# Mixture-of-experts down-projection weights loaded in six larger parts, with transpose strides, landing semaphores and reuse waits reworked to match

A Trainium2 kernel in raw Bass, reviewed for correctness before it was run.

## The reference

~~~python
import math
import jax
import jax.numpy as jnp
from jax import lax
import numpy as np
D_MODEL = 1024
BATCH = 1
SEQ = 256
DEPTH = 2
MEM_LEN = 256
POOL_WIDTH = D_MODEL // 2
POOL_GROUPS = 4
POOL_WINDOWS = (2, 4, 8, 16)
POOL_GROUP_IN = POOL_WIDTH // POOL_GROUPS
POOL_GROUP_OUT = D_MODEL // POOL_GROUPS
CONV_WIDTH = D_MODEL // 2
CONV_KERNEL = 31
IN_COLS = POOL_WIDTH + 2 * CONV_WIDTH + 2 * D_MODEL
N_XHEADS = 4
XHEAD_DIM = D_MODEL // N_XHEADS
D_FF = 2816
N_EXPERTS = 8
TOP_K = 2
N_DENSE = (DEPTH + 1) // 2
N_MOE = DEPTH // 2
EPS = 1e-6
kernel_name = "hybrid_pool_conformer_xattn_moe_trunk"
def rmsnorm(x, g):
    xf = x.astype(jnp.float32)
    y = xf * lax.rsqrt(jnp.mean(xf * xf, axis=-1, keepdims=True) + EPS)
    return (y * g.astype(jnp.float32)).astype(x.dtype)
def layernorm(x, g, b):
    xf = x.astype(jnp.float32)
    mu = jnp.mean(xf, axis=-1, keepdims=True)
    var = jnp.mean(jnp.square(xf - mu), axis=-1, keepdims=True)
    y = (xf - mu) * lax.rsqrt(var + EPS)
    return (y * g.astype(jnp.float32) + b.astype(jnp.float32)).astype(x.dtype)
def causal_multiscale_pool(u, w_pool, pool_scale):
    B, S, _ = u.shape
    ug = u.reshape(B, S, POOL_GROUPS, POOL_GROUP_IN).astype(jnp.float32)
    cs = jnp.cumsum(ug, axis=1)
    t = jnp.arange(1, S + 1, dtype=jnp.float32)
    outs = []
    for g, w in enumerate(POOL_WINDOWS):
        c = cs[:, :, g]
        lag = jnp.pad(c, ((0, 0), (w, 0), (0, 0)))[:, :S]
        cnt = jnp.minimum(t, float(w))[None, :, None]
        outs.append((c - lag) / cnt - ug[:, :, g])
    pooled = jnp.stack(outs, axis=2).astype(u.dtype)
    y = jnp.einsum('bsgc,gcd->bsgd', pooled, w_pool)
    return y.reshape(B, S, D_MODEL) * pool_scale
def conformer_conv(v, w_dw, b_dw, ln_g, ln_b, w_pw):
    a, b = jnp.split(v, 2, axis=-1)
    u = a * jax.nn.sigmoid(b)
    u = lax.conv_general_dilated(
        u, w_dw, window_strides=(1,), padding=[(CONV_KERNEL - 1, 0)],
        dimension_numbers=('NWC', 'WIO', 'NWC'),
        feature_group_count=CONV_WIDTH) + b_dw
    u = jax.nn.silu(layernorm(u, ln_g, ln_b))
    return u @ w_pw
def memory_cross_attention(h, m, w_q, w_kv, w_o):
    B, S, _ = h.shape
    M = m.shape[1]
    q = (h @ w_q).reshape(B, S, N_XHEADS, XHEAD_DIM)
    k, v = jnp.split(m @ w_kv, 2, axis=-1)
    k = k.reshape(B, M, N_XHEADS, XHEAD_DIM)
    v = v.reshape(B, M, N_XHEADS, XHEAD_DIM)
    s = jnp.einsum('bshd,bmhd->bhsm', q, k).astype(jnp.float32) * (XHEAD_DIM ** -0.5)
    p = jax.nn.softmax(s, axis=-1).astype(v.dtype)
    o = jnp.einsum('bhsm,bmhd->bshd', p, v).reshape(B, S, D_MODEL)
    return o @ w_o
def swiglu(h, w_gu, w_down):
    g, u = jnp.split(h @ w_gu, 2, axis=-1)
    return (jax.nn.silu(g) * u) @ w_down
def moe_swiglu(h, w_router, b_router, w_gu, w_down):
    B, S, D = h.shape
    tok = h.reshape(B * S, D)
    logits = tok.astype(jnp.float32) @ w_router.astype(jnp.float32) + b_router.astype(jnp.float32)
    top_v, top_i = lax.top_k(logits, TOP_K)
    gates = jax.nn.softmax(top_v, axis=-1)
    combine = jnp.sum(jax.nn.one_hot(top_i, N_EXPERTS, dtype=jnp.float32) * gates[..., None], axis=1)
    out = jnp.zeros((B * S, D), jnp.float32)
    for e in range(N_EXPERTS):
        out = out + combine[:, e:e + 1] * swiglu(tok, w_gu[e], w_down[e]).astype(jnp.float32)
    return out.reshape(B, S, D).astype(h.dtype)
def setup_inputs(seed: int = 0) -> dict:
    key = jax.random.key(seed)
    ks = iter(jax.random.split(key, 32))
    f32 = jnp.float32
    def w(shape, fan_in):
        return jax.random.normal(next(ks), shape, f32) * (fan_in ** -0.5)
    def gain(shape):
        return 1.0 + 0.01 * jax.random.normal(next(ks), shape, f32)
    def bias(shape):
        return 0.01 * jax.random.normal(next(ks), shape, f32)
    return {
        "x": jax.random.normal(next(ks), (BATCH, SEQ, D_MODEL), f32),
        "mem": jax.random.normal(next(ks), (BATCH, MEM_LEN, D_MODEL), f32),
        "g_mix": gain((DEPTH, D_MODEL)),
        "w_in": w((DEPTH, D_MODEL, IN_COLS), D_MODEL),
        "w_pool": w((DEPTH, POOL_GROUPS, POOL_GROUP_IN, POOL_GROUP_OUT), POOL_GROUP_IN),
        "pool_scale": 1.0 + 0.02 * jax.random.normal(next(ks), (DEPTH, D_MODEL), f32),
        "w_dw": w((DEPTH, CONV_KERNEL, 1, CONV_WIDTH), CONV_KERNEL),
        "b_dw": bias((DEPTH, CONV_WIDTH)),
        "conv_ln_g": gain((DEPTH, CONV_WIDTH)),
        "conv_ln_b": bias((DEPTH, CONV_WIDTH)),
        "w_conv_out": w((DEPTH, CONV_WIDTH, D_MODEL), CONV_WIDTH),
        "w_mix_out": w((DEPTH, D_MODEL, D_MODEL), D_MODEL),
        "g_xattn": gain((DEPTH, D_MODEL)),
        "g_mem": gain((DEPTH, D_MODEL)),
        "w_xq": w((DEPTH, D_MODEL, D_MODEL), D_MODEL),
        "w_xkv": w((DEPTH, D_MODEL, 2 * D_MODEL), D_MODEL),
        "w_xo": w((DEPTH, D_MODEL, D_MODEL), D_MODEL),
        "g_ffn": gain((DEPTH, D_MODEL)),
        "w_ffn_gu": w((N_DENSE, D_MODEL, 2 * D_FF), D_MODEL),
        "w_ffn_down": w((N_DENSE, D_FF, D_MODEL), D_FF),
        "w_router": w((N_MOE, D_MODEL, N_EXPERTS), D_MODEL),
        "b_router": bias((N_MOE, N_EXPERTS)),
        "w_moe_gu": w((N_MOE, N_EXPERTS, D_MODEL, 2 * D_FF), D_MODEL),
        "w_moe_down": w((N_MOE, N_EXPERTS, D_FF, D_MODEL), D_FF),
        "g_final": gain((D_MODEL,)),
    }
def reference(x, mem, g_mix, w_in, w_pool, pool_scale, w_dw, b_dw, conv_ln_g, conv_ln_b,
              w_conv_out, w_mix_out, g_xattn, g_mem, w_xq, w_xkv, w_xo, g_ffn,
              w_ffn_gu, w_ffn_down, w_router, b_router, w_moe_gu, w_moe_down, g_final):
    split_at = [POOL_WIDTH, POOL_WIDTH + 2 * CONV_WIDTH]
    for i in range(DEPTH):
        h = rmsnorm(x, g_mix[i])
        u_pool, v_conv, gate_logits = jnp.split(h @ w_in[i], split_at, axis=-1)
        gate_pool, gate_conv = jnp.split(jax.nn.sigmoid(gate_logits), 2, axis=-1)
        y_pool = causal_multiscale_pool(u_pool, w_pool[i], pool_scale[i])
        y_conv = conformer_conv(v_conv, w_dw[i], b_dw[i], conv_ln_g[i], conv_ln_b[i], w_conv_out[i])
        x = x + (gate_pool * y_pool + gate_conv * y_conv) @ w_mix_out[i]
        h = rmsnorm(x, g_xattn[i])
        m = rmsnorm(mem, g_mem[i])
        x = x + memory_cross_attention(h, m, w_xq[i], w_xkv[i], w_xo[i])
        h = rmsnorm(x, g_ffn[i])
        if i % 2 == 0:
            x = x + swiglu(h, w_ffn_gu[i // 2], w_ffn_down[i // 2])
        else:
            x = x + moe_swiglu(h, w_router[i // 2], b_router[i // 2], w_moe_gu[i // 2], w_moe_down[i // 2])
    return rmsnorm(x, g_final)
_drawn_inputs = setup_inputs
def setup_inputs(seed=0):
    import zlib
    import numpy as np
    out = dict(_drawn_inputs(seed))
    spreads = {}
    factors = {'g_mix': 3.067,
     'conv_ln_g': 6.317,
     'conv_ln_b': 4.026,
     'g_xattn': 8.0,
     'g_mem': 8.0,
     'g_final': 185.002,
     'g_ffn': 8.0,
     'b_router': 64.0}
    for name, (base, spread) in spreads.items():
        noise = np.random.default_rng([zlib.crc32(name.encode()), seed]).standard_normal(out[name].shape)
        drawn = base * np.exp(spread * noise) if base else spread * noise
        out[name] = jnp.asarray(drawn.astype(out[name].dtype))
    for name, factor in factors.items():
        out[name] = (out[name] * factor).astype(out[name].dtype)
    return out
~~~

## The kernel before

This version passed the check below.

Parts that the change does not touch are left out, as marked.

~~~python
import math
from contextlib import ExitStack
import concourse.bass as bass
from concourse import mybir
F32 = mybir.dt.float32
F32R = mybir.dt.float32r
I32 = mybir.dt.int32
ALU = mybir.AluOpType
ACT = mybir.ActivationFunctionType
X_AXIS = mybir.AxisListType.X
P = 128
EPS = 1e-6
UNIT = 2048
RING_A = 4
RING_M = 11
HL = 3
WARM = 7
WARM_UP = (11, 7)
HALF = P // 2
LIGHT = (1, 3, 5, 7)
LOOP_FROM = 6
SEGS = ((0, 512), (512, 512), (1024, 384))
TURN_T = {22: 1, 23: 2, 24: 3, 26: 4, 28: 5}
TURN_ROWS = {27: 0, 29: 1}
GATED_AT = (20, 21, 21, 22, 23, 24)
HT_AT = (21, 22, 24, 26, 28, 30)
ROWS_AT = (28, 30)
# ... lines 28 to 70 left out
def trunk(nc, x, mem, g_mix, w_in, w_pool, pool_scale, w_dw, b_dw, conv_ln_g, conv_ln_b, w_conv_out,
          w_mix_out, g_xattn, g_mem, w_xq, w_xkv, w_xo, g_ffn, w_ffn_gu, w_ffn_down, w_router,
          b_router, w_moe_gu, w_moe_down, g_final, out):
    DEPTH, D = g_mix.shape
    S = x.shape[1]
    KC = D // P
    NT = S // P
    CW = w_dw.shape[3]
    CC = CW // P
    TAPS = w_dw.shape[1]
    PAD = TAPS - 1
    WINDOWS = (2, 4, 8, 16)
    PPAD = max(WINDOWS)
    NH = 4
    HD = D // NH
    FF = w_ffn_down.shape[1]
    FB = 256
    NB = FF // FB
    NE = w_moe_gu.shape[1]
    VROWS = 4 * DEPTH * KC + DEPTH * KC + 3 * DEPTH * CC
    assert (D, S, CW, DEPTH, NE) == (1024, 256, 512, 2, 8) and NB * FB == FF and VROWS <= P
    units = stream_plan(DEPTH, NB)
    NA = len(units)
    index = {u: n for n, u in enumerate(units)}
    NM = 3 * RING_M
    NS = len(SEGS)
    MP = -(-FF // 512)
    MWID = [min(512, FF - 512 * j) for j in range(MP)]
    LAP = [lap_parts(u, FF) for u in range(RING_M)]
    LAST_ROW = [LAP[u][-1][0] for u in range(RING_M)]
# ... lines 101 to 104 left out
    def norm_id(kind, L):
        return {"mix": (0, 4), "mem": (1, 1), "xattn": (2, 5), "ffn": (3, 6), "final": (7, 7)}[kind][L]
    def plan_norm(kind, L, at=(4, 5, 6, 7), pieces=range(4)):
        for b in pieces:
            plan.add(("norm", norm_id(kind, L), b), at[b])
    V_BANK, COUT_BANK, MIX_BANK = (6, 0), 2, (6, 4)
    XT_BANK = (4, 5, 6, 7, 0)
# ... lines 112 to 177 left out
    GATHER_BANK = (1, 6, 7, 4)
# ... lines 179 to 182 left out
    M_BANK = (0, 5, 2, 1, 6, 7)
    ROWS_BANK = (0, 1)
    SC_BANK = (0, 5, 2, 6)
    LIGHT_ROWS = (1, 4)
    LIGHT_G, LIGHT_U = M_BANK[0:NS], M_BANK[3:3 + NS]
# ... lines 188 to 194 left out
    with ExitStack() as ctx:
        def sb(name, shape, dt=F32):
            return ctx.enter_context(nc.sbuf_tensor(name, shape, dt))
        def sem(name):
            return ctx.enter_context(nc.semaphore(name))
        bank = [ctx.enter_context(nc.psum_tensor(f"bank{b}", [P, 512], F32)) for b in range(8)]
        bank_full = [sem(f"bank_full{b}") for b in range(8)]
        def share(*users):
            made = []
            for tensors in users:
                with ExitStack() as scope:
                    made += [scope.enter_context(nc.sbuf_tensor(n, s, d)) for n, s, d in tensors]
# ... lines 207 to 210 left out
        QKV = RING_A * UNIT
# ... lines 212 to 243 left out
        WH = sb("WH", [P, HL, UNIT], F32R)
        WL = sb("WL", [P, HL, UNIT], F32R)
# ... lines 246 to 259 left out
        XH, XF = share([("XH", [P, KC, S], F32R)], [("XF", [P, KC, S], F32)])
# ... lines 261 to 270 left out
        PM = sb("PM", [P, NT, P])
# ... lines 272 to 274 left out
        PT = PTf[:, 0:NT, P:2 * P]
# ... lines 276 to 297 left out
        SEL = chosen[:, :].bitcast(F32).rearrange("p (t e) -> p t e", t=NT)
# ... lines 299 to 303 left out
        KEY, CAP, SLOT, SPILL = LOG[:, 0], LOG[:, 1], L2[:, 0], L2[:, 1]
        ABOVE, FEW, OVER, FINAL = BEATEN[:, 0], BEATEN[:, 1], BEATS[:, 0], BEATS[:, 1]
# ... lines 306 to 316 left out
        xrows = nc.dram_tensor("xrows", [2 * NE * P, D], F32).ap()
# ... lines 318 to 322 left out
        GC = {"mix": 0, "xattn": DEPTH * KC, "mem": 2 * DEPTH * KC, "ffn": 3 * DEPTH * KC}
# ... lines 324 to 367 left out
        y_out, y_stored, early_go, early_in, early_add = (sem(n) for n in (
            "y_evicted", "y_stored", "early_go", "early_in", "early_added"))
        nit_ready, PM_ready, PM0_ready, PT_ready, g_hi, g_lo, out_ready, stored = (
            sem(n) for n in ("nit_ready", "PM_ready", "PM0_ready", "PT_ready", "gather_hi",
                             "gather_lo", "out_ready", "stored"))
        first_half, hi_half, lo_half, gmix_in, first_hi, first_lo = (sem(n) for n in (
            "first_half", "hi_half", "lo_half", "gmix_in", "first_hi", "first_lo"))
        gained, out_scaled = sem("gained"), sem("out_scaled")
        order_ready, first_rows, scatter_done = (sem(n) for n in ("order_ready", "first_rows", "scatter_done"))
        light_used, light_gu, light_y, light_silu, light_h, light_T, light_hT = (sem(n) for n in (
            "light_part_used", "light_gu_done", "light_y_done", "light_silu_done", "light_h_ready",
            "light_hT_turned", "light_hT_ready"))
        part_landed = [sem(f"part_landed{s}") for s in range(RING_M)]
        DOWN_SEM = (0, 1, 2, 8, 3, 4, 5, 9, 6, 7, 10)
        light_rows, PT_turned = sem("light_rows_turned"), sem("PT_turned")
        ROUTE_RANK, ROUTE_DIFF, ROUTE_COUNT, ROUTE_PICK, ROUTE_SORT = 9, 12, 13, 14, 24
        DISPATCH_STEPS = 41
        POOL_STEPS = 2 + 3 * CC
        def full(label):
            b, k = plan.of[label]
            return bank_full[b], k
        def upto(turn, each, first):
            return turn * each + first
        def heavy(turn, each, first):
            if isinstance(turn, int) and turn <= LOOP_FROM:
                return (turn + 1) // 2 * each + first
# ... lines 394 to 428 left out
            moe_used.append(n_used)
        used_per = n_used
        def through(n):
            label = last_result(*units[n])
            return full(label) if label else (unit_used, used_at[n])
        def mthrough(i, turn):
            off, label = i // NM, moe_result(i % NM)
            if label:
                b, k = per.of[label]
                return bank_full[b], heavy(turn, per.used[b], off * per.used[b] + base[b] + k)
            return unit_used, heavy(turn, used_per, off * used_per + used_base + moe_used[i % NM])
        def light_through(stage, k, nth):
            last = k == (10 if stage == 2 else KC - 1)
            if last:
                return (light_y, nth + 1) if stage == 2 else (light_gu, nth * 2 * NS + stage * NS + NS)
            return light_used, nth * 24 + 7 * stage + k + 1
        xn_b = xn[:, :, :].rearrange("p t d -> p (t d)")
        s1 = xn_b[:, 0:W1].rearrange("p (c s) -> p c s", c=CC)
        s2 = xn_b[:, W1:W1 + W2].rearrange("p (c s) -> p c s", c=CC - 1)
        views = ((pu, 0), (s1, 0), (s2, 1), (s1, 0), (s2, 1))
        part = early_h[:, 0:512].rearrange("p (c s) -> p c s", c=2)
        XN = {("mix", 0): 0, ("mem", 0): 1, ("mix", 1): 2, ("ffn", 1): 3}
        def xadd(L, stage, i):
            return 12 * L + {"mix": 0, "xo": 4, "ffn": 8}[stage] + i + 1
        def read(label):
            kind, *r = label
            if kind in ("vec", "vec2"):
                return vec_ready, 1 if kind == "vec" else 4
# ... lines 457 to 467 left out
            L = r[0]
# ... lines 469 to 516 left out
        def gu_src(w, j):
            v = w.rearrange("(k p) (s f) -> p k s f", p=P, s=2)
            return v[:, 4 * (j % 2):4 * (j % 2) + 4, :, (j // 2) * FB:(j // 2) * FB + FB]
        def wdst(kind, slot):
            r = raw[slot]
            if kind in ("a", "b", "pin", "gate", "k", "q"):
# ... lines 523 to 530 left out
        def gathered(b):
            return bank[GATHER_BANK[b]][:, :].rearrange("p (c s) -> p c s", c=2)[:, :, 0:P]
        def heavy_sg(j):
            if j < 4:
                return (sgm, hhm)[j // 2][:, j % 2 * 512:j % 2 * 512 + 512]
            return sg_end[:, (j - 4) * 512:(j - 4) * 512 + MWID[j]]
        def light_sg(j):
            return (sgm[:, 0:512], sgm[:, 512:1024], hhm[:, 0:384])[j]
        def rows_T(b, turn):
# ... lines 540 to 545 left out
        def _(sp):
            sp.dma_start(xs[:, 0, :], x[0].rearrange("(t p) d -> p t d", p=P)[:, 0]).then_inc(x_in[0], 16)
            sp.dma_start(rows[0:DEPTH * KC, 0, :], g_mix.rearrange("l (k p) -> (l k) p", p=P)).then_inc(gmix_in, 16)
            sp.dma_start(wdst("a", 0)[:, 0:4], wsrc(*units[0])[:, 0:4]).then_inc(first_half, 16)
            sp.dma_start(wdst("a", 0)[:, 4:8], wsrc(*units[0])[:, 4:8]).then_inc(raw_landed[0], 16)
            sp.dma_start(wdst("b", 1), wsrc(*units[1])).then_inc(raw_landed[1], 16)
            r = DEPTH * KC
            for src in (g_xattn, g_mem, g_ffn, pool_scale, b_dw, conv_ln_g, conv_ln_b):
# ... lines 554 to 559 left out
            for n, (kind, L, j) in list(enumerate(units))[2:]:
                if n == 3:
                    sp.dma_start(mem_in, mem[0].rearrange("(t p) d -> p t d", p=P)).then_inc(mem_in_s, 16)
                if n >= RING_A:
                    sp.wait_ge(lo_ready, n - RING_A + 1)
                dst, src = wdst(kind, n % RING_A), wsrc(kind, L, j)
                if kind == "gu":
                    for s in range(2):
                        sp.dma_start(dst[:, :, s, :], src[:, :, s, :]).then_inc(raw_landed[n % RING_A], 16)
                else:
                    sp.dma_start(dst, src).then_inc(raw_landed[n % RING_A], 16)
            def load_row(e, stage, r):
                w = w_moe_gu[0].rearrange("e (k p) (s f) -> e k s p f", p=P, s=2)
                src = w[bass.ds(e, 1), r, stage].rearrange("o p f -> (o p) f")
                sp.dma_start(arena[:, r * FF:r * FF + FF], src).then_inc(part_landed[r], 16)
            def load_down(e, u, light):
                half = FF // 2
                if light and u == 10:
                    w = w_moe_down[0].rearrange("e (h f) n -> e f h n", h=2)
                    src = w[bass.ds(e, 1), half - P:half].rearrange("o p h n -> (o p) h n")
                    sp.dma_start(wdst("down", u), src).then_inc(part_landed[DOWN_SEM[u]], 16)
                    return
                f0 = u // 5 * half + u % 5 * 256 if light else u * 256
                src = w_moe_down[0][bass.ds(e, 1), f0:f0 + 256].rearrange("o (p k) n -> (o p) (k n)", k=2)
                sp.dma_start(raw[u], src).then_inc(part_landed[DOWN_SEM[u]], 16)
            def row_end(r):
                return (r * FF + FF - 1) // UNIT
            def down_used(turn, u):
                if isinstance(turn, int) and turn in LIGHT:
                    sp.wait_ge(*light_through(2, u, LIGHT.index(turn)))
                else:
                    sp.wait_ge(lo_ready, heavy(turn, NM, NA + 2 * RING_M + u + 1))
            def load_turn(e, turn, nth=None, last=False, gate_rows=True):
                for r in range(KC):
                    if not gate_rows:
                        continue
                    if isinstance(turn, int):
                        down_used(turn - 1, row_end(r))
                    else:
                        if not last:
                            sp.wait_ge(*light_through(2, row_end(r), LIGHT.index(LOOP_FROM - 1)))
                        sp.wait_ge(lo_ready, heavy(turn, NM, max(NA - RING_M + row_end(r) + 1, LOOP_FROM // 2 * NM)))
                    load_row(e, 0, r)
                for r in range(KC):
                    if nth is None:
                        sp.wait_ge(lo_ready, heavy(turn, NM, NA + row_end(r) + 1))
                    else:
                        sp.wait_ge(*light_through(0, r, nth))
                    load_row(e, 1, r)
                    if r == 4 and gate_rows and not last:
                        load_rows(turn + 1, turn, rows_of(turn + 1))
                for u in range(RING_M):
                    if nth is None:
                        sp.wait_ge(lo_ready, heavy(turn, NM, NA + RING_M + u + 1))
                    else:
                        sp.wait_ge(*light_through(1, LAST_ROW[u], nth))
                    load_down(e, u, nth is not None)
            last_dense = {i: max(n for n in range(NA) if n % RING_A == i) for i in range(RING_A)}
            for r in (0, 3, 1, 2, 4, 5, 6, 7):
                if r < 3:
                    for i in range(r * FF // UNIT, min(RING_A - 1, row_end(r)) + 1):
                        sp.wait_ge(lo_ready, last_dense[i] + 1)
                elif r == 3:
                    sp.wait_ge(s_lo, CC * DEPTH)
                    sp.wait_ge(o_lo, 4 * DEPTH)
                load_row(0, 0, r)
            load_turn(0, 0, gate_rows=False)
            def load_rows(e, turn, count=P):
                sp.wait_ge(g_lo, upto(turn, 2, 4))
                sp.dma_start(xg[0:count], xblock[bass.ds(e, 1), 0:count].rearrange("o p d -> (o p) d")
                             ).then_inc(xg_in, 16)
# ... lines 631 to 645 left out
                m, t = divmod(r, 2)
                sp.wait_ge(out_ready, r)
                sp.dma_start(out[0].rearrange("(t p) d -> p t d", p=P)[:, t, m * 512:m * 512 + 512],
                             xn[:, t, m * 512:m * 512 + 512]).then_inc(stored, 16)
            sp.wait_ge(stored, 4 * 16)
        LANDS = {"gu": 32}
        landed = [0] * RING_A
        dense_landed = []
        for n, (kind, L, j) in enumerate(units):
            landed[n % RING_A] += LANDS.get(kind, 16)
            dense_landed.append(landed[n % RING_A])
        def row_in(stage, r, turn):
            return part_landed[r], upto(turn, 48, 16 * stage + 16)
        def down_in(u, turn):
            s = DOWN_SEM[u]
            return part_landed[s], upto(turn, 48, 48) if s < KC else upto(turn, 16, 16)
        def part_in(i, turn):
            lap, u = divmod(i, RING_M)
            return down_in(u, turn) if lap == 2 else row_in(lap, LAST_ROW[u], turn)
        @block.gpsimd
        def _(pool):
            g = nc.gpsimd
            g.memset(ident[:, :], 0.0).then_inc(c_id0, 1)
            g.memset(upper, 1.0).then_inc(c_id0, 1)
            g.memset(ones, 1.0).then_inc(c_one, 1)
            pool.wait_ge(c_id0, 2)
            g.affine_select(out=ident[:, :], in_=ident[:, :], compare_op=ALU.not_equal, fill=1.0, base=0,
                            pattern=[[-1, P]], channel_multiplier=1).then_inc(c_id, 1)
            g.affine_select(out=upper, in_=upper, compare_op=ALU.is_ge, fill=0.0, base=0,
                            pattern=[[1, P]], channel_multiplier=-1).then_inc(c_id, 1)
            g.iota(iota[:, :], pattern=[[1, P]], base=1, channel_multiplier=0,
# ... lines 677 to 682 left out
            for c, w in enumerate(WINDOWS):
                g.tensor_scalar(m16[:, c, :], m16[:, c, :], float(w), None, ALU.min).then_inc(c_cnt0, 1)
            g.memset(zeros, 0.0).then_inc(zeros_set, 1)
            g.memset(mhalf[:, :], -0.5).then_inc(c_half, 1)
# ... lines 687 to 780 left out
            pool.wait_ge(g_lo, 4)
            g.dma_start(xg[0:HALF], xblock[1, 0:HALF]).then_inc(first_rows, 16)
            pool.wait_ge(gate_pair, 2)
            link(g.tensor_scalar(stored_rows[:, :], cnts[:, 0:1], float(NE * P), float((NE - 1) * P), ALU.mult, ALU.add))
# ... lines 785 to 803 left out
            pool.wait_ge(y_stored, stored_before(turn))
            pool.wait_ge(g_lo, upto(turn, 2, 4))
            pool.sem_inc(early_go, 1)
            pool.wait_ge(xrows_out, 2 * NT * 16)
# ... lines 808 to 813 left out
        def _(act):
            a = nc.scalar
            def hi(n):
# ... lines 817 to 824 left out
                a.activation(WH[:, n % HL, 0:width(n)], s[:, 0:width(n)], ACT.Copy).then_inc(hi_ready, 1)
            def squares(N, src, pieces, ready):
                for i, (m, t) in enumerate(pieces):
                    act.wait_ge(*ready(i, t))
# ... lines 829 to 831 left out
            BY_HALF = [(m, t) for m in range(2) for t in range(NT)]
            BY_TILE = [(m, t) for t in range(NT) for m in range(2)]
            def norm_hi(kind, L, pieces=range(4)):
                N = norm_id(kind, L)
# ... lines 836 to 842 left out
            def mix_hi(L, b):
                N = norm_id("mix", L)
# ... lines 845 to 850 left out
                a.activation(XH[:, 1, :], bk(("chunk1", L))[:, 0:S], ACT.Copy,
                             scale=gcol("mix", L, 1)).then_inc(ht_hi, 1)
            def x_squares(kind, L, stage, m):
                squares(norm_id(kind, L), xs, BY_HALF[2 * m:2 * m + 2],
                        lambda i, t: (x_add, xadd(L, stage, 2 * m + i)))
# ... lines 856 to 888 left out
            act.wait_ge(first_half, 16)
            a.activation(WH[:, 0, 0:1024], raw[0][:, 0:1024], ACT.Copy).then_inc(hi_half, 1)
            act.wait_ge(vec_ready, 1)
            for b in range(4):
                mix_hi(0, b)
                if b == 1:
                    act.wait_ge(raw_landed[0], 16)
                    a.activation(WH[:, 0, 1024:2048], raw[0][:, 1024:2048], ACT.Copy).then_inc(hi_ready, 1)
            act.dma_start(wr[:, :, :], w_router[0].rearrange("(k p) e -> p k e", p=P)).then_inc(router_in, 16)
            hi(1)
            for n, (kind, L, j) in enumerate(units):
# ... lines 900 to 931 left out
                if (kind, L, j) in (("b", 0, 1), ("gu", 0, 5)):
                    ML = 0 if kind == "b" else 1
# ... lines 934 to 1030 left out
                if (kind, L, j) == ("xo", 1, 3):
                    N = norm_id("ffn", 1)
# ... lines 1033 to 1079 left out
            act.sem_inc(y_stored, 16)
            def rows_hi(b, turn, rows_full, whole, half):
                act.wait_ge(*rows_full)
                if half:
# ... lines 1084 to 1089 left out
                if whole:
                    a.activation(XH[:, 4 * b:4 * b + 4, 0:P], rows_T(b, turn), ACT.Copy).then_inc(g_hi, 1)
            def light_scalar(turn, nth, last=False):
                for j in range(NS):
                    act.wait_ge(light_gu, nth * 2 * NS + j + 1)
                    a.activation(light_sg(j), bank[LIGHT_G[j]][:, 0:SEGS[j][1]], ACT.Silu).then_inc(light_silu, 1)
                for j, (o, w) in enumerate(SEGS):
                    act.wait_ge(light_T, nth * NS + j + 1)
                    a.activation(hTf[:, o:o + w], bank[LIGHT_G[j]][:, 0:w], ACT.Copy).then_inc(light_hT, 1)
                if last:
                    act.wait_ge(PT_turned, 1)
# ... lines 1101 to 1105 left out
                act.wait_ge(y_stored, stored_before(turn))
                act.wait_ge(light_y, nth + 1)
                a.activation(ysb[:, 0:512], bank[3][:, :], ACT.Copy).then_inc(y_out, 2)
                if last:
                    return
                act.wait_ge(y_out, upto(turn, 2, 4))
                for m in range(2):
                    act.dma_start(xblock[turn, 0:HALF, m * 512:m * 512 + 512], ysb[m * HALF:m * HALF + HALF, 0:512]
                                  ).then_inc(y_stored, 16)
            def turn_scalar(turn, next_rows):
                def hi_m(i):
                    act.wait_ge(*part_in(i, turn))
                    act.wait_ge(*mthrough(i - HL, turn))
                    a.activation(WH[:, (NA + i) % HL, :], raw[i % RING_M], ACT.Copy).then_inc(hi_ready, 1)
                def silu(j):
                    act.wait_ge(*mfull(("g", j), turn))
                    a.activation(heavy_sg(j), mbk(("g", j))[:, 0:MWID[j]], ACT.Silu).then_inc(silu_done, 1)
                def hT_hi_m(j):
                    act.wait_ge(*mfull(("hT", j), turn))
                    if j >= 2:
                        act.wait_ge(*mthrough(2 * RING_M + 2 * j - 3, turn))
                    o = j % 2 * 512
                    a.activation(hThm[:, o:o + MWID[j]], mbk(("hT", j))[:, 0:MWID[j]], ACT.Copy).then_inc(hT_hi, 1)
                def rows_hi_m(b):
                    rows_hi(b, turn, mfull(("rowsT", b), turn), *next_rows)
# ... lines 1131 to 1146 left out
                for m in range(2):
                    act.wait_ge(*mfull(("y", m), turn))
                    a.activation(ysb[:, m * 512:m * 512 + 512], bank[3 + m][:, :], ACT.Copy).then_inc(y_out, 1)
                act.wait_ge(y_out, upto(turn, 2, 4))
                if isinstance(turn, int) and turn == 0:
                    act.wait_ge(xrows_out, 2 * NT * 16)
# ... lines 1153 to 1161 left out
            with act.Fori(LOOP_FROM, n) as it:
                act.wait_ge(tab_ready, it - (LOOP_FROM - 1))
                a.activation(cnts[:, 3:4], cnts[:, 2:3], ACT.Silu).then_inc(tab_ready, 1)
                turn_scalar(it, (True, True))
# ... lines 1166 to 1175 left out
        def _(dve):
# ... lines 1177 to 1179 left out
            def lo(n):
# ... lines 1181 to 1183 left out
                v.tensor_tensor(WL[:, n % HL, 0:w], s[:, 0:w], WH[:, n % HL, 0:w].bitcast(F32),
                                ALU.subtract).then_inc(lo_ready, 1)
            def lo_expert(i, half):
                if half == 0:
                    dve.wait_ge(hi_ready, NA + i + 1)
                hs = slice(half * 1024, half * 1024 + 1024)
                return v.tensor_tensor(WL[:, (NA + i) % HL, hs], raw[i][:, hs],
                                       WH[:, (NA + i) % HL, hs].bitcast(F32), ALU.subtract)
            def norm_var(N):
                dve.wait_ge(sq_done, 4 * N + 4)
                v.scalar_tensor_tensor(vv[:, N, :], ss[:, N, :, 0], EPS, ss[:, N, :, 1], ALU.add,
                                       ALU.add).then_inc(var_ready, 1)
            def norm_scale(N, src):
                norm_var(N)
                dve.wait_ge(rstd_ready, N + 1)
                for t in range(NT):
                    v.tensor_scalar(xn[:, t], src[:, t], rs[:, N, t:t + 1], None, ALU.mult).then_inc(xn_ready, 1)
            def norm_lo(kind, L, pieces=range(4)):
                N = norm_id(kind, L)
# ... lines 1203 to 1210 left out
            def mix_lo(L, b):
                N = norm_id("mix", L)
# ... lines 1213 to 1221 left out
            def conv_taps(L, count):
                for _ in range(count):
# ... lines 1224 to 1229 left out
                    if k == 0:
                        if c % 2 == 0:
                            dve.wait_ge(cu_ready, 2 * L + half + 1)
                        v.tensor_scalar(acc[:, c, :], cu[:, c, 0:S], tap(L, 0, c), col(BD0, L, CC, c),
                                        ALU.mult, ALU.add).then_inc(conv_step, 1)
# ... lines 1235 to 1238 left out
                    conv_n[0] += 1
            def sum_chunks(src, done_so_far):
                v.tensor_tensor(part, src[:, 0:2, :], src[:, 2:4, :], ALU.add).then_inc(csum, 1)
                dve.wait_ge(csum, done_so_far + 1)
                v.tensor_tensor(part[:, 0, :], part[:, 0, :], part[:, 1, :], ALU.add).then_inc(csum, 1)
# ... lines 1244 to 1310 left out
            for n, (kind, L, j) in enumerate(units):
# ... lines 1312 to 1341 left out
                if (kind, L, j) in (("pin", 0, 0), ("gu", 0, 5)):
                    ML = 0 if kind == "pin" else 1
# ... lines 1344 to 1424 left out
                if (kind, j) == ("q", 1):
                    N = norm_id("xattn", L)
# ... lines 1427 to 1584 left out
            def sort_experts(part):
# ... lines 1586 to 1599 left out
                if part == 3:
# ... lines 1601 to 1603 left out
                    v.tensor_copy(order[:, :], order_f[0:1, :]).then_inc(order_ready, 1)
            def rows_lo(b, turn, whole, half):
                if not whole:
                    return
                dve.wait_ge(g_hi, upto(turn, 2, 4 + b + 1))
                v.tensor_tensor(XL[:, 4 * b:4 * b + 4, 0:P], rows_T(b, turn),
                                XH[:, 4 * b:4 * b + 4, 0:P].bitcast(F32), ALU.subtract).then_inc(g_lo, 1)
            def add_early(p):
# ... lines 1612 to 1618 left out
                v.scalar_tensor_tensor(xs[:, t, ms], early[j][:, ms], early_gate[:, j:j + 1], xs[:, t, ms],
                                       ALU.mult, ALU.add).then_inc(early_add, 1)
            def light_vector(turn, nth, last=False):
                if last:
                    dve.wait_ge(dispatch, DISPATCH_STEPS)
# ... lines 1624 to 1630 left out
                for j, (o, w) in enumerate(SEGS):
                    dve.wait_ge(light_silu, nth * NS + j + 1)
                    dve.wait_ge(light_gu, nth * 2 * NS + NS + j + 1)
                    v.tensor_tensor(light_sg(j), light_sg(j), bank[LIGHT_U[j]][:, 0:w], ALU.mult).then_inc(light_h, 1)
                if not last:
                    for b in range(2):
                        rows_lo(b, turn, True, False)
            def turn_vector(turn, next_rows):
                def lo_m(i):
                    dve.wait_ge(hi_ready, heavy(turn, NM, NA + i + 1))
                    v.tensor_tensor(WL[:, (NA + i) % HL, :], raw[i % RING_M],
                                    WH[:, (NA + i) % HL, :].bitcast(F32), ALU.subtract).then_inc(lo_ready, 1)
                def hT_lo_m(j):
                    o = j % 2 * 512
                    dve.wait_ge(hT_hi, heavy(turn, MP, NB + 1 + j + 1))
                    v.tensor_tensor(hTlm[:, o:o + MWID[j]], mbk(("hT", j))[:, 0:MWID[j]],
                                    hThm[:, o:o + MWID[j]].bitcast(F32), ALU.subtract).then_inc(hT_lo, 1)
                def gated(j):
                    dve.wait_ge(silu_done, heavy(turn, MP, 2 * NB + j + 1))
                    dve.wait_ge(*mfull(("u", j), turn))
                    v.tensor_tensor(heavy_sg(j), heavy_sg(j), mbk(("u", j))[:, 0:MWID[j]], ALU.mult
# ... lines 1652 to 1687 left out
            N = norm_id("final", 0)
# ... lines 1689 to 1701 left out
        def _(pe):
# ... lines 1703 to 1713 left out
            def split(n):
                pe.wait_ge(lo_ready, n + 1)
                return WH[:, n % HL, :], WL[:, n % HL, :]
            def to_feature_major(kind, L, src, ready, pieces=range(4)):
                for b in pieces:
                    label = ("norm", norm_id(kind, L), b)
# ... lines 1720 to 1736 left out
            def norm_T(kind, L):
                to_feature_major(kind, L, xn, lambda t: (xn_ready, 2 * XN[kind, L] + t + 1))
            def x_T(kind, L, stage, m):
                N, pieces = norm_id(kind, L), (2 * m, 2 * m + 1)
                ps = {b: claim(("norm", N, b)) for b in pieces}
                for t in range(NT):
                    pe.wait_ge(x_add, xadd(L, stage, 2 * m + t))
                    for b in pieces:
                        for c in range(2):
# ... lines 1746 to 1761 left out
            def other_vectors():
# ... lines 1763 to 1766 left out
                R = TAPS * CC
                for L in range(DEPTH):
                    te.transpose(ps[:, P + L * R:P + L * R + R], rows[0:R, 1 + L, :], ident[0:R, 0:R])
                done(te.matmul(ps[:, 504:504 + NE], ones[0:1, :], brow[0:1, :], start=True, stop=True), ("vec2",))
            def feature_major(n, label, right_h, right_l, k_chunks, cols, ready=None):
                wh, wl = split(n)
                wh = wh.rearrange("p (k n) -> p k n", k=k_chunks)
# ... lines 1774 to 1798 left out
            def first_unit(n, L):
# ... lines 1800 to 1802 left out
                for k in range(KC):
                    if k % 4 == 0:
                        pe.wait_ge(*((lo_half, 1) if k + n == 0 else (lo_ready, n + 1)))
                    pe.wait_ge(*((ht_lo, 4 * norm_id("mix", L) + k // 2 + 1) if k else (first_lo, L + 1)))
                    for ct in range(2):
# ... lines 1808 to 2118 left out
            def claim_m(label, turn):
# ... lines 2120 to 2122 left out
                if back and isinstance(turn, int) and turn == 0:
                    pe.wait_ge(*read(plan.last[per.of[label][0]]))
                else:
                    pe.wait_ge(*mread(prev, back, turn))
# ... lines 2127 to 2129 left out
            def rows_m(b, turn, ps):
                if isinstance(turn, int) and turn == 0:
                    pe.wait_ge(first_rows, 16)
                else:
                    pe.wait_ge(xg_in, upto(turn, 16, 0))
                for c in range(4):
                    ins = te.transpose(ps[:, c * P:c * P + P], xg[:, (4 * b + c) * P:(4 * b + c) * P + P],
                                       ident[:, :])
                return ins
            def light_tensor(turn, nth, last=False):
                def both(outs, lefts, rights, start, stop):
                    for r in range(2):
                        ins = te.matmul(outs[r * HALF:r * HALF + HALF], lefts, rights[r], start=start, stop=stop)
                    return ins
                for stage, banks in enumerate((LIGHT_G, LIGHT_U)):
                    for r in range(KC):
                        if stage == 0 and r in (0, 4):
                            pe.wait_ge(g_lo, upto(turn, 2, 3 + r // 4))
                        pe.wait_ge(*row_in(stage, r, turn))
                        for j, (o, w) in enumerate(SEGS):
                            at = r * FF + o
                            ins = both(bank[banks[j]][:, 0:w], XF[:, r, P:P + HALF],
                                       (arena[:, at:at + w], arena[:, at + FF // 2:at + FF // 2 + w]), r == 0, r == KC - 1)
                            if r == KC - 1:
                                ins.then_inc(light_gu, 1)
                        if r < KC - 1:
                            ins.then_inc(light_used, 1)
                for j, (o, w) in enumerate(SEGS):
                    pe.wait_ge(light_h, nth * NS + j + 1)
                    for c in range(w // P):
                        f = c // 2 * 2 * P
                        cols = light_sg(j)[:, f + c % 2:f + 2 * P:2] if 4 * j + c < 10 else light_sg(j)[:, f:f + P]
                        ins = te.transpose(bank[LIGHT_G[j]][:, c * P:c * P + P], cols, ident[:, :])
                    ins.then_inc(light_T, 1)
                pe.wait_ge(y_out, upto(turn, 2, 2))
                for u in range(11):
                    if u in (0, 2, 4):
                        pe.wait_ge(light_hT, nth * NS + u // 2 + 1)
                    pe.wait_ge(*down_in(u, turn))
                    w = raw[u]
                    for k in range(2):
                        o = (2 * (u % 5) + k) * P + u // 5 * HALF if u < 10 else 10 * P + k * HALF
                        ins = both(bank[3], hTf[:, o:o + HALF],
                                   (w[:, k * 1024:k * 1024 + 512], w[:, k * 1024 + 512:k * 1024 + 1024]),
                                   (u, k) == (0, 0), (u, k) == (10, 1))
                    ins.then_inc(light_y if u == 10 else light_used, 1)
                    if u in (5, 7) and not last:
                        b = u // 2 - 2
                        rows_m(b, turn, bank[LIGHT_ROWS[b]]).then_inc(light_rows, 1)
                    if u == 7 and last:
                        pe.wait_ge(PM_ready, 1)
                        for t in range(NT):
                            ins = te.transpose(bank[LIGHT_ROWS[0]][:, t * P:t * P + P], PM[:, t, :], ident[:, :])
                        ins.then_inc(PT_turned, 1)
            def turn_tensor(turn, first=False):
                def hT_m(j):
                    pe.wait_ge(h_ready, heavy(turn, MP, 2 * NB + j + 1))
                    ps = claim_m(("hT", j), turn)
                    for c in range(MWID[j] // P):
                        f = c // 2 * 2 * P
                        ins = te.transpose(ps[:, c * P:c * P + P], heavy_sg(j)[:, f + c % 2:f + 2 * P:2], ident[:, :])
                    done_m(ins, ("hT", j))
                for i in range(NM):
                    lap, u = divmod(i, RING_M)
                    if lap == 2 and u % 2 == 0:
                        pe.wait_ge(hT_lo, heavy(turn, MP, NB + 1 + u // 2 + 1))
                    pe.wait_ge(lo_ready, heavy(turn, NM, NA + i + 1))
                    wh, wl = WH[:, (NA + i) % HL, :], WL[:, (NA + i) % HL, :]
                    if lap < 2:
                        kind = "gu"[lap]
                        for r, j, o, f, w in LAP[u]:
                            if r == 0:
                                claim_m((kind, j), turn)
                            if lap == 0 and (j, f) == (0, 0) and (r % 2 == 0 if first else r in (0, 4)):
                                pe.wait_ge(g_lo, r // 2 + 1 if first else upto(turn, 2, 3 + r // 4))
                            ins = mm3(mbk((kind, j))[:, f:f + w], XH[:, r, 0:P], XL[:, r, 0:P], wh[:, o:o + w],
                                      wl[:, o:o + w], r == 0, r == KC - 1 and f + w == MWID[j])
# ... lines 2207 to 2243 left out
            pe.wait_ge(PT_ready, 1)
            pe.wait_ge(y_out, upto(n, 2, 4))
            for r in (0, 2, 1, 3):
                m, t = divmod(r, 2)
# ... lines 2248 to 2250 left out
_INS = ["x", "mem", "g_mix", "w_in", "w_pool", "pool_scale", "w_dw", "b_dw", "conv_ln_g", "conv_ln_b",
        "w_conv_out", "w_mix_out", "g_xattn", "g_mem", "w_xq", "w_xkv", "w_xo", "g_ffn", "w_ffn_gu",
        "w_ffn_down", "w_router", "b_router", "w_moe_gu", "w_moe_down", "g_final"]
def kernel(**inputs):
# ... lines 2255 to 2259 left out
    for name in _INS:
        a = np.ascontiguousarray(inputs[name])
        arrays[f"in_{name}"] = a
        args.append(nc.dram_tensor(f"in_{name}", a.shape, mybir.dt.from_np(a.dtype), kind="ExternalInput").ap())
    out = nc.dram_tensor("out", inputs["x"].shape, F32, kind="ExternalOutput").ap()
# ... lines 2265 to 2268 left out
~~~

## The change

Each expert's down matrix used to arrive in eleven 256-row DMAs. It now arrives in six, of 512 rows (256 for the last) in heavy turns and of one SEGS segment (512, 512, 384 per half) in light turns, so each partition reads a longer contiguous run. The transposes of the gated activations take the matching stride, so partition p of chunk c lines up with row p·k+c of the part. The parts share the landing semaphores of the gate and up rows, which cuts those semaphores from eleven to eight. The loader's reuse waits are computed from each part's end in the arena.

~~~diff
--- before.py
+++ after.py
@@ -376,10 +376,11 @@
         order_ready, first_rows, scatter_done = (sem(n) for n in ("order_ready", "first_rows", "scatter_done"))
         light_used, light_gu, light_y, light_silu, light_h, light_T, light_hT = (sem(n) for n in (
             "light_part_used", "light_gu_done", "light_y_done", "light_silu_done", "light_h_ready",
             "light_hT_turned", "light_hT_ready"))
-        part_landed = [sem(f"part_landed{s}") for s in range(RING_M)]
-        DOWN_SEM = (0, 1, 2, 8, 3, 4, 5, 9, 6, 7, 10)
+        part_landed = [sem(f"part_landed{s}") for s in range(KC)]
+        DOWN_SEM = (0, 1, 2, 4, 5, 6)
+        assert MP == 2 * NS == len(DOWN_SEM)
         light_rows, PT_turned = sem("light_rows_turned"), sem("PT_turned")
         ROUTE_RANK, ROUTE_DIFF, ROUTE_COUNT, ROUTE_PICK, ROUTE_SORT = 9, 12, 13, 14, 24
         DISPATCH_STEPS = 41
         POOL_STEPS = 2 + 3 * CC
@@ -437,12 +438,17 @@
                 b, k = per.of[label]
                 return bank_full[b], heavy(turn, per.used[b], off * per.used[b] + base[b] + k)
             return unit_used, heavy(turn, used_per, off * used_per + used_base + moe_used[i % NM])
         def light_through(stage, k, nth):
-            last = k == (10 if stage == 2 else KC - 1)
+            last = k == (MP if stage == 2 else KC) - 1
             if last:
                 return (light_y, nth + 1) if stage == 2 else (light_gu, nth * 2 * NS + stage * NS + NS)
-            return light_used, nth * 24 + 7 * stage + k + 1
+            return light_used, nth * (2 * KC - 2 + MP - 1) + (KC - 1) * stage + k + 1
+        def down_part(d, light):
+            if light:
+                o, w = SEGS[d % NS]
+                return d // NS * (FF // 2) + o, w
+            return 512 * d, MWID[d]
         xn_b = xn[:, :, :].rearrange("p t d -> p (t d)")
         s1 = xn_b[:, 0:W1].rearrange("p (c s) -> p c s", c=CC)
         s2 = xn_b[:, W1:W1 + W2].rearrange("p (c s) -> p c s", c=CC - 1)
         views = ((pu, 0), (s1, 0), (s2, 1), (s1, 0), (s2, 1))
@@ -571,34 +577,30 @@
             def load_row(e, stage, r):
                 w = w_moe_gu[0].rearrange("e (k p) (s f) -> e k s p f", p=P, s=2)
                 src = w[bass.ds(e, 1), r, stage].rearrange("o p f -> (o p) f")
                 sp.dma_start(arena[:, r * FF:r * FF + FF], src).then_inc(part_landed[r], 16)
-            def load_down(e, u, light):
-                half = FF // 2
-                if light and u == 10:
-                    w = w_moe_down[0].rearrange("e (h f) n -> e f h n", h=2)
-                    src = w[bass.ds(e, 1), half - P:half].rearrange("o p h n -> (o p) h n")
-                    sp.dma_start(wdst("down", u), src).then_inc(part_landed[DOWN_SEM[u]], 16)
-                    return
-                f0 = u // 5 * half + u % 5 * 256 if light else u * 256
-                src = w_moe_down[0][bass.ds(e, 1), f0:f0 + 256].rearrange("o (p k) n -> (o p) (k n)", k=2)
-                sp.dma_start(raw[u], src).then_inc(part_landed[DOWN_SEM[u]], 16)
+            def load_down(e, d, light):
+                f0, w = down_part(d, light)
+                src = w_moe_down[0][bass.ds(e, 1), f0:f0 + w].rearrange("o (p k) n -> (o p) (k n)", p=P)
+                sp.dma_start(arena[:, f0 * 8:f0 * 8 + w * 8], src).then_inc(part_landed[DOWN_SEM[d]], 16)
             def row_end(r):
                 return (r * FF + FF - 1) // UNIT
-            def down_used(turn, u):
+            def light_down_over(r):
+                return min(d for d in range(MP) if 8 * sum(down_part(d, True)) >= r * FF + FF)
+            def down_used(turn, r):
                 if isinstance(turn, int) and turn in LIGHT:
-                    sp.wait_ge(*light_through(2, u, LIGHT.index(turn)))
+                    sp.wait_ge(*light_through(2, light_down_over(r), LIGHT.index(turn)))
                 else:
-                    sp.wait_ge(lo_ready, heavy(turn, NM, NA + 2 * RING_M + u + 1))
+                    sp.wait_ge(lo_ready, heavy(turn, NM, NA + 2 * RING_M + row_end(r) + 1))
             def load_turn(e, turn, nth=None, last=False, gate_rows=True):
                 for r in range(KC):
                     if not gate_rows:
                         continue
                     if isinstance(turn, int):
-                        down_used(turn - 1, row_end(r))
+                        down_used(turn - 1, r)
                     else:
                         if not last:
-                            sp.wait_ge(*light_through(2, row_end(r), LIGHT.index(LOOP_FROM - 1)))
+                            sp.wait_ge(*light_through(2, light_down_over(r), LIGHT.index(LOOP_FROM - 1)))
                         sp.wait_ge(lo_ready, heavy(turn, NM, max(NA - RING_M + row_end(r) + 1, LOOP_FROM // 2 * NM)))
                     load_row(e, 0, r)
                 for r in range(KC):
                     if nth is None:
@@ -607,14 +609,15 @@
                         sp.wait_ge(*light_through(0, r, nth))
                     load_row(e, 1, r)
                     if r == 4 and gate_rows and not last:
                         load_rows(turn + 1, turn, rows_of(turn + 1))
-                for u in range(RING_M):
+                for d in range(MP):
+                    end = 8 * sum(down_part(d, nth is not None)) - 1
                     if nth is None:
-                        sp.wait_ge(lo_ready, heavy(turn, NM, NA + RING_M + u + 1))
+                        sp.wait_ge(lo_ready, heavy(turn, NM, NA + RING_M + end // UNIT + 1))
                     else:
-                        sp.wait_ge(*light_through(1, LAST_ROW[u], nth))
-                    load_down(e, u, nth is not None)
+                        sp.wait_ge(*light_through(1, end // FF, nth))
+                    load_down(e, d, nth is not None)
             last_dense = {i: max(n for n in range(NA) if n % RING_A == i) for i in range(RING_A)}
             for r in (0, 3, 1, 2, 4, 5, 6, 7):
                 if r < 3:
                     for i in range(r * FF // UNIT, min(RING_A - 1, row_end(r)) + 1):
@@ -654,15 +657,14 @@
         for n, (kind, L, j) in enumerate(units):
             landed[n % RING_A] += LANDS.get(kind, 16)
             dense_landed.append(landed[n % RING_A])
         def row_in(stage, r, turn):
-            return part_landed[r], upto(turn, 48, 16 * stage + 16)
-        def down_in(u, turn):
-            s = DOWN_SEM[u]
-            return part_landed[s], upto(turn, 48, 48) if s < KC else upto(turn, 16, 16)
+            return part_landed[r], upto(turn, 48 if r in DOWN_SEM else 32, 16 * stage + 16)
+        def down_in(d, turn):
+            return part_landed[DOWN_SEM[d]], upto(turn, 48, 48)
         def part_in(i, turn):
             lap, u = divmod(i, RING_M)
-            return down_in(u, turn) if lap == 2 else row_in(lap, LAST_ROW[u], turn)
+            return down_in(u // 2, turn) if lap == 2 else row_in(lap, LAST_ROW[u], turn)
         @block.gpsimd
         def _(pool):
             g = nc.gpsimd
             g.memset(ident[:, :], 0.0).then_inc(c_id0, 1)
@@ -2156,28 +2158,27 @@
                             ins.then_inc(light_used, 1)
                 for j, (o, w) in enumerate(SEGS):
                     pe.wait_ge(light_h, nth * NS + j + 1)
                     for c in range(w // P):
-                        f = c // 2 * 2 * P
-                        cols = light_sg(j)[:, f + c % 2:f + 2 * P:2] if 4 * j + c < 10 else light_sg(j)[:, f:f + P]
-                        ins = te.transpose(bank[LIGHT_G[j]][:, c * P:c * P + P], cols, ident[:, :])
+                        ins = te.transpose(bank[LIGHT_G[j]][:, c * P:c * P + P], light_sg(j)[:, c:w:w // P],
+                                           ident[:, :])
                     ins.then_inc(light_T, 1)
                 pe.wait_ge(y_out, upto(turn, 2, 2))
-                for u in range(11):
-                    if u in (0, 2, 4):
-                        pe.wait_ge(light_hT, nth * NS + u // 2 + 1)
-                    pe.wait_ge(*down_in(u, turn))
-                    w = raw[u]
-                    for k in range(2):
-                        o = (2 * (u % 5) + k) * P + u // 5 * HALF if u < 10 else 10 * P + k * HALF
-                        ins = both(bank[3], hTf[:, o:o + HALF],
-                                   (w[:, k * 1024:k * 1024 + 512], w[:, k * 1024 + 512:k * 1024 + 1024]),
-                                   (u, k) == (0, 0), (u, k) == (10, 1))
-                    ins.then_inc(light_y if u == 10 else light_used, 1)
-                    if u in (5, 7) and not last:
-                        b = u // 2 - 2
+                for d in range(MP):
+                    half, j = divmod(d, NS)
+                    if half == 0:
+                        pe.wait_ge(light_hT, nth * NS + j + 1)
+                    pe.wait_ge(*down_in(d, turn))
+                    f0, w = down_part(d, True)
+                    for c in range(w // P):
+                        o, at = (4 * j + c) * P + half * HALF, 8 * f0 + c * 1024
+                        ins = both(bank[3], hTf[:, o:o + HALF], (arena[:, at:at + 512], arena[:, at + 512:at + 1024]),
+                                   (d, c) == (0, 0), (d, c) == (MP - 1, w // P - 1))
+                    ins.then_inc(light_y if d == MP - 1 else light_used, 1)
+                    if d in (2, 3) and not last:
+                        b = d - 2
                         rows_m(b, turn, bank[LIGHT_ROWS[b]]).then_inc(light_rows, 1)
-                    if u == 7 and last:
+                    if d == 3 and last:
                         pe.wait_ge(PM_ready, 1)
                         for t in range(NT):
                             ins = te.transpose(bank[LIGHT_ROWS[0]][:, t * P:t * P + P], PM[:, t, :], ident[:, :])
                         ins.then_inc(PT_turned, 1)
@@ -2185,10 +2186,9 @@
                 def hT_m(j):
                     pe.wait_ge(h_ready, heavy(turn, MP, 2 * NB + j + 1))
                     ps = claim_m(("hT", j), turn)
                     for c in range(MWID[j] // P):
-                        f = c // 2 * 2 * P
-                        ins = te.transpose(ps[:, c * P:c * P + P], heavy_sg(j)[:, f + c % 2:f + 2 * P:2], ident[:, :])
+                        ins = te.transpose(ps[:, c * P:c * P + P], heavy_sg(j)[:, c:MWID[j]:MWID[j] // P], ident[:, :])
                     done_m(ins, ("hT", j))
                 for i in range(NM):
                     lap, u = divmod(i, RING_M)
                     if lap == 2 and u % 2 == 0:
~~~

## The check

The check is the build for the chip, then a run in the instruction-level simulator with its race detector on. The run must end, and the outputs must be finite and agree with the reference within bounds. The ways it can end:

A. it passes
B. a data race: two accesses to the same memory (SBUF, PSUM or DRAM) that nothing orders, a PSUM bank conflict among them
C. a semaphore race: a wait that different increments can meet, or an increment or clear that is not ordered with a wait and can change what the wait sees
D. deadlock or hang: instructions wait on each other for ever, whether the build finds the cycle, the simulator stops, or the run times out
E. NaN or inf turns up in an output or on the way
F. wrong values: finite, but they differ from the reference by more than the check allows
G. a read of memory that was never written or still holds another tile's data, or an access out of bounds
H. the build refuses the kernel: no space, an operand or instruction that the hardware rules do not allow, or a check of the builder such as low-precision accumulation
I. the chip stops the program with an error

## The review, before the run

**Layout, heavy.** Part d writes `arena[:, f0 * 8:f0 * 8 + w * 8]`, units 2d and 2d+1, and part 5 writes unit 10. Partition p holds rows 512d+4p+c, or 2p+c in part 5. `heavy_sg(j)[:, c:MWID[j]:MWID[j] // P]` gives 128 columns with the same mapping. Unit u still holds chunks 2(u%2) and 2(u%2)+1, so the unit-wise consumer needs no change. Safe.

**Layout, light.** Strides are 4, 4, 3, each giving 128 columns. hTf column `(4 * j + c) * P + half * HALF` and arena offset `8 * f0 + c * 1024` agree. Start is (0,0) and stop is (5,2). Safe.

**light_used.** A turn makes 7+7+5 = 19 increments, and `2 * KC - 2 + MP - 1` is 19. Stage 2 starts at 15. Safe.

**Arena overwrites.**
- A heavy part waits for lo of unit 2d+1 (10 for the last). A light part waits for up row `end // FF` = 1, 2, 3, 5, 6, 7. Both cover the bytes written.
- Next gate rows after a light turn wait for parts 0, 1, 2, 2, 3, 4, 5, 5, which cover each row. After a heavy turn they wait for lo of units 1, 2, 4, 5, 6, 8, 9, 10, which also cover the bytes.
- No data overlap found.

**PSUM.** Rows are transposed into banks 1 and 4 after d = 2 and 3. Bank 1 was read by DVE before `light_h`. The `y_out` wait covers the previous turn's y banks. Safe.

**Landing semaphores: totals.** Semaphores 0, 1, 2, 4, 5, 6 gain 48 per turn; 3 and 7 gain 32. `row_in` and `down_in` match these totals.

**Landing semaphores: order.** Totals are not enough. Here, where the waits count one DMA at a time, the next increment of a shared semaphore must not start until the previous DMA on it is known to have landed.
- Up row, then down part: DOWN_SEM (0,1,2,4,5,6) lies below the rows already consumed, in light turns (1,2,3,5,6,7) and in heavy ones (1,2,4,5,7,7). Safe.
- Light turn, then next gate row: rows 0, 1, 2, 4, 5, 6 wait for parts 0, 1, 2, 3, 4, 5. Safe.
- Heavy turn, then next gate row: `NA + 2 * RING_M + row_end(r) + 1` gives units 1, 2, 4, 6, 8, 9 for those rows. With two units per part, these are parts 0, 1, 2, 3, 4 and **4**.

Row 6 ends at column 19711, so `row_end(6)` is 9, in part 4. Semaphore 6 also carries part 5, which is unit 10 alone. SP can therefore issue `load_row(e, 0, 6)` of turn 1 once DVE has finished unit 9 of turn 0. Neither part 5's landing nor ACT's wait for it is ordered before that. Both DMAs add 16 to `part_landed[6]`.

ACT's `hi_m(32)` waits for 48. With 32 from the two rows, the last 16 may come from part 5, from turn 1's row 6, or from a mixture.

No other visible edge closes this. DVE's lo of unit 9 needs only ACT's hi of unit 9. ACT takes units in order, and HT_AT and ROWS_AT end at index 30. Both DMAs come from SP, but the Trainium skill's DMA page says completion on one issuing queue is not FIFO, and warns about two in-flight DMAs sharing one semaphore.

The old table gave unit 10 semaphore 10 to itself, and its other entries satisfied the heavy bound. Semaphore 7 would fit part 5, because row 7 waits for unit 10. The bytes of row 6 (16896–19711) and part 5 (20480 on) are disjoint, so this is a semaphore fault before it is a data fault. It recurs at every heavy-to-next boundary, including the loop.

A weaker instance: ACT waits twice for each part of two units, and row 1 of the next turn is ordered only after unit 2, not after unit 3's repeated wait. That repeat is already satisfied, so it is harmless in value.

**Least trusted place:** `DOWN_SEM = (0, 1, 2, 4, 5, 6)`, its last entry, against `down_used` in heavy turns. The remaining doubt is whether the detector credits same-queue DMAs with order.

Chances: A 14%, B 5%, C 73%, D 2%, E 1%, F 3%, G 1%, H 1%, I 0%.

Forecast: C

## The result

The version failed with a semaphore race.

~~~text
SemaphoreRace: SP (I-392) increments semaphore 242:part_landed6 from 48 to 64 and is not ordered after Activation (I-2676)'s wait for it >= 48, which can be met by SP (I-340) (incremented it to 48) and also by this update: on hardware the wait may pass after either.
~~~

## The repair

A later version passed the same check. Against the failing version:

~~~diff
--- before.py
+++ after.py
@@ -372,19 +372,19 @@
                              "gather_lo", "out_ready", "stored"))
         first_half, hi_half, lo_half, gmix_in, first_hi, first_lo = (sem(n) for n in (
             "first_half", "hi_half", "lo_half", "gmix_in", "first_hi", "first_lo"))
         gained, out_scaled = sem("gained"), sem("out_scaled")
         order_ready, first_rows, scatter_done = (sem(n) for n in ("order_ready", "first_rows", "scatter_done"))
         light_used, light_gu, light_y, light_silu, light_h, light_T, light_hT = (sem(n) for n in (
             "light_part_used", "light_gu_done", "light_y_done", "light_silu_done", "light_h_ready",
             "light_hT_turned", "light_hT_ready"))
         part_landed = [sem(f"part_landed{s}") for s in range(KC)]
-        DOWN_SEM = (0, 1, 2, 4, 5, 6)
+        DOWN_SEM = (0, 1, 2, 4, 5, 7)
         assert MP == 2 * NS == len(DOWN_SEM)
         light_rows, PT_turned = sem("light_rows_turned"), sem("PT_turned")
         ROUTE_RANK, ROUTE_DIFF, ROUTE_COUNT, ROUTE_PICK, ROUTE_SORT = 9, 12, 13, 14, 24
         DISPATCH_STEPS = 41
         POOL_STEPS = 2 + 3 * CC
         def full(label):
             b, k = plan.of[label]
             return bank_full[b], k
         def upto(turn, each, first):
~~~

## Why

**The fault.** `DOWN_SEM = (0, 1, 2, 4, 5, 6)` gives the last down part, d = 5, the landing semaphore of gate and up row 6. At the end of turn 0, a heavy turn, nothing orders the next turn's load of row 6 after the wait for part 5.

**The increments of `part_landed[6]`, in SP's program order.**
1. Gate row 6 of turn 0 takes it to 16.
2. Up row 6 takes it to 32.
3. Down part 5 takes it to 48. The tool names this one SP (I-340).
4. Gate row 6 of turn 1 takes it to 64. This is SP (I-392).

**The wait.** `part_in` maps lap 2 with `down_in(u // 2, turn)`, so only u = 10, that is i = 32, reaches part 5. `down_in(5, 0)` asks for `upto(turn, 48, 48)`, which is 48 at turn 0. That is the wait in ACT's `hi_m(32)`, the tool's Activation (I-2676).

**The missing order.** Turn 0 is heavy, since `LIGHT = (1, 3, 5, 7)`. Before loading row 6 for turn 1, SP runs `sp.wait_ge(lo_ready, heavy(turn, NM, NA + 2 * RING_M + row_end(r) + 1))`. Row 6 ends at 7 × 2816 − 1 = 19711, and 19711 // 2048 = 9, so the threshold is NA + 22 + 9 + 1 = NA + 32. That value is reached by DVE's `lo_m(31)`, which needs `hi_m(31)`. The wait under suspicion is in `hi_m(32)`, one unit later.

SP may therefore issue row 6 while part 5 is still in flight and ACT has not passed its wait. With 32 already counted, the remaining 16 can come from part 5, from row 6, or from some engines of each. The tool reports that the wait may pass after either update. Both DMAs come from SP, and the checker does not treat that as ordering their completions.

SP's reuse wait does protect the bytes that row 6 overwrites. Row 6 fills columns 16896 to 19711, and part 5 starts at 2560 × 8 = 20480. The reuse bound was computed for bytes, and it is one unit too early for the shared semaphore. Before the change, unit 10 had semaphore 10 to itself.

**The repair.** One entry changes, from 6 to 7. Row 7 ends at 22527, and 22527 // 2048 = 10, so its load waits for NA + 33, the count that `lo_m(32)` supplies. That comes after `hi_m(32)`, hence after the wait for part 5.

The other boundaries that part 5 now meets on semaphore 7 also hold in the unrolled turns:
- Part 5 follows up row 7. A light turn waits for row 22527 // 2816 = 7. A heavy turn waits for the lo of unit 10 in the up lap, whose last row is 7.
- After a light turn, row 7 waits for `light_down_over(7)`, which is part 5.

The totals follow without a further edit, because `row_in` uses `48 if r in DOWN_SEM else 32`. Row 6 drops to 32 per turn and row 7 rises to 48.

This cures the race and does not merely silence the check, because the next increment now cannot begin until the wait has been passed. The repair changes no other line, and the version passed.

**What the runs also show.** Parts 1 to 4 are waited for twice in a heavy turn. For each of them the next gate row is ordered, by the edges shown, after the first wait only. For part 1, for example, row 1 waits for unit 2 while unit 3 repeats the wait. Those entries are unchanged in the passing version, so, unless a line left out adds an order, the checker accepts a repeated wait that the same engine has already satisfied.

**What is not settled.** The message covers the first heavy-to-light boundary only. The same arithmetic applies after turns 2 and 4, but no run reports it there. The loop and the last turn depend partly on lines left out.

## On a chip

It could do harm: the Trainium skill's DMA page says completion on one issuing queue is not FIFO, and reports stale reads on trn2 when two DMAs in flight share a semaphore and early engine completions of the second fill the count. Here, by the code, ACT could round unit 10 into WH while part of it still holds up row 7. No chip run is shown, and part 5 is issued earlier than row 6, so how often this would happen is unknown.

## The review in hindsight

The forecast and the place were right. The deciding step was to go beyond "Totals are not enough" and list, for each shared semaphore, which part the next gate row's wait covers: "parts 0, 1, 2, 3, 4 and **4**". That list exposed row 6 waiting for unit 9 while its semaphore also carried unit 10. The review also named semaphore 7 as a fit, and the repair uses it.

Two small flaws remain. The "weaker instance" was given for row 1 only, although the same pattern holds for parts 2, 3 and 4 with rows 2, 4 and 5. It was closed by the value already being satisfied, and the passing run is consistent with that. The statement that the fault "recurs at every heavy-to-next boundary, including the loop" went further than the evidence, since the loop's order depends partly on lines left out.

## What to carry to other kernels

When DMAs are regrouped and their landing semaphores merged, matching totals prove little. For each semaphore, show that every increment a wait does not count is issued only after the ones it counts are known to have landed, as when the consumer has passed that wait. A reuse wait derived from byte ranges protects the bytes; it protects a shared semaphore only if it also reaches the unit whose wait uses that semaphore. Work the last, shorter part out separately, since its unit mapping differs from the rest, and do not count two DMAs' increments of one semaphore as ordered because one queue issued both.
